# A change to a kernel

A Trainium2 kernel in raw Bass for eight cores. Each change is traced through the code before it is run; then its result is given, and at the end why.

## The inputs

From the reference program:

~~~python
D_MODEL = 1024
BATCH = 16
SEQ = 2048
DEPTH = 1
HEAD_DIM = 64
ATTN_GROUPS = ((128, 1), (512, 4), (2048, 16))
ATTN_WIDTH = 3 * D_MODEL // 4
N_ATTN_HEADS = ATTN_WIDTH // HEAD_DIM
HEADS_PER_GROUP = N_ATTN_HEADS // len(ATTN_GROUPS)
ATTN_OUT_WIDTH = HEADS_PER_GROUP * HEAD_DIM
FOURIER_WIDTH = D_MODEL // 4
FOURIER_GROUPS = 4
FOURIER_GROUP_DIM = FOURIER_WIDTH // FOURIER_GROUPS
ROPE_THETA = 500000.0
ROPE_DIM = HEAD_DIM // 4
MEM_LEN = 256
CROSS_HEADS = 4
CROSS_HEAD_DIM = D_MODEL // CROSS_HEADS
D_FF = 4 * D_MODEL
QUERY_BLOCK = 64
EPS = 1e-6
IN_WIDTH = FOURIER_WIDTH + 3 * ATTN_WIDTH + 2 * D_MODEL
NEG_BIG = -1e30
kernel_name = 'hybrid_fourier_dilated_encoder_block'
def setup_inputs(seed: int = 0) -> dict:
    key = jax.random.key(seed)
    ks = jax.random.split(key, 20)
    f32 = jnp.float32
    def nrm(k, shape, fan_in):
        return jax.random.normal(k, shape, f32) * (fan_in ** -0.5)
    def gain(k, shape):
        return 1.0 + 0.01 * jax.random.normal(k, shape, f32)
    return {
        'x': jax.random.normal(ks[0], (BATCH, SEQ, D_MODEL), f32),
        'mem': jax.random.normal(ks[1], (BATCH, MEM_LEN, D_MODEL), f32),
        'norm_mix': gain(ks[2], (DEPTH, D_MODEL)),
        'w_in': nrm(ks[3], (DEPTH, D_MODEL, IN_WIDTH), D_MODEL),
        'fourier_mix': nrm(ks[4], (DEPTH, FOURIER_GROUPS, FOURIER_GROUP_DIM, FOURIER_GROUP_DIM), FOURIER_GROUP_DIM),
        'w_fourier_branch': nrm(ks[5], (DEPTH, FOURIER_WIDTH, D_MODEL), FOURIER_WIDTH),
        'w_attn_branch': nrm(ks[6], (DEPTH, ATTN_OUT_WIDTH, D_MODEL), ATTN_OUT_WIDTH),
        'w_mix_out': nrm(ks[7], (DEPTH, D_MODEL, D_MODEL), D_MODEL),
        'norm_cross': gain(ks[8], (DEPTH, D_MODEL)),
        'norm_mem': gain(ks[9], (DEPTH, D_MODEL)),
        'w_cq': nrm(ks[10], (DEPTH, D_MODEL, D_MODEL), D_MODEL),
        'w_ckv': nrm(ks[11], (DEPTH, D_MODEL, 2 * D_MODEL), D_MODEL),
        'w_co': nrm(ks[12], (DEPTH, D_MODEL, D_MODEL), D_MODEL),
        'norm_mlp': gain(ks[13], (DEPTH, D_MODEL)),
        'w_up': nrm(ks[14], (DEPTH, D_MODEL, D_FF), D_MODEL),
        'w_down': nrm(ks[15], (DEPTH, D_FF, D_MODEL), D_FF),
        'norm_final': gain(ks[16], (D_MODEL,)),
    }
~~~

## The kernel

This version passes the check below. Parts that the changes do not touch are left out, as marked.

~~~python
import contextlib
import numpy as np
import ml_dtypes
import concourse.bass as bass
import concourse.mybir as mybir
from concourse.bass_utils import run_bass_kernel_spmd
F32 = mybir.dt.float32
BF16 = mybir.dt.bfloat16
AF = mybir.ActivationFunctionType
ALU = mybir.AluOpType
S = 2048
D = 1024
# ... lines 13 to 19 left out
        self.sem = sem
        self.values = values.setdefault(name, {})
        self.n = 0
    def one(self, key):
        self.n += 1
        self.values[key] = self.n
        return 1
# ... lines 27 to 30 left out
    def at(self, key):
        return self.values.get(key, 1)
# ... lines 33 to 36 left out
    def wait_ge(self, sem, value):
        if self.past.get(sem.num, 0) < value:
            self.past[sem.num] = value
            self.e.wait_ge(sem, value)
class Banks:
# ... lines 42 to 45 left out
    def take(self, b, edge, key):
        before = self.ends[b]
        self.ends[b] = (edge, key)
        self.bank[edge.name, key] = b
        return before
    def ring(self, edge, key, lo=0):
        b = lo + self.n[lo] % (8 - lo)
        self.n[lo] += 1
        return b, self.take(b, edge, key)
    def of(self, edge, key):
        return self.bank.get((edge.name, key), 0)
# ... lines 57 to 65 left out
        before = self.ends.get(self.order[i - self.n], self.none) if i >= self.n else self.none
# ... lines 67 to 71 left out
def host_constants():
# ... lines 73 to 87 left out
    first, last = left & (kp >= 64), right & (kp < 64)
    band = np.abs(kp - q) <= 64
# ... lines 90 to 106 left out
    last = np.zeros((128, 512))
    last[0:1] = table(np.cos, 2 * q, np.array([[512]]))
    rows = [table(np.cos, 2 * q, t), last, table(np.cos, 2 * q + 1, t), -table(np.sin, 2 * q, t), -table(np.sin, 2 * q + 1, t + 1)]
# ... lines 110 to 128 left out
CONST_SPECS = [
# ... lines 130 to 132 left out
    ('ropec', [128, S], BF16), ('ropes', [128, S], BF16), ('alt', [128, 1], BF16),
]
W_SPECS = [
    ('norm_mix', [D]), ('w_in', [D, 4608]), ('fourier_mix', [4, 64, 64]), ('w_fourier_branch', [256, D]),
    ('w_attn_branch', [256, D]), ('w_mix_out', [D, D]), ('norm_cross', [D]), ('norm_mem', [D]),
    ('w_cq', [D, D]), ('w_ckv', [D, 2 * D]), ('w_co', [D, D]), ('norm_mlp', [D]),
    ('w_up', [D, 4 * D]), ('w_down', [4 * D, D]), ('norm_final', [D]),
# ... lines 140 to 185 stand in the diff
    dr = {}
    dr['x'] = nc.dram_tensor("x", [nseq, S, D], F32, kind="ExternalInput").ap()
    dr['mem'] = nc.dram_tensor("mem", [nseq, 256, D], F32, kind="ExternalInput").ap()
    for name, shp in W_SPECS:
        dr[name] = nc.dram_tensor(name, shp, F32, kind="ExternalInput").ap()
    for name, shp, dt in CONST_SPECS:
        dr[name] = nc.dram_tensor(name, shp, dt, kind="ExternalInput").ap()
    out_d = nc.dram_tensor("out", [nseq, S, D], F32, kind="ExternalOutput").ap()
    sizes = [('const', 2816), ('memnT', 2048), ('wring', NSLOT * 4096), ('hT', 8 * 2048), ('temps', 4096),
             ('yfT', 2 * 2048), ('ya', 4 * 2048), ('X', 16 * 1024 * 2), ('U', 15360)]
    off, total = {}, 0
    for name, n in sizes:
        off[name] = total
        total += n
    with contextlib.ExitStack() as es:
        A = es.enter_context(nc.sbuf_tensor("arena", [128, total], BF16))
        PSt = es.enter_context(nc.psum_tensor("ps", [128, 8, 512], F32))
# ... lines 203 to 207 left out
        def view(at, size, dt=BF16, pat=None, **kw):
            v = A[:, at:at + size]
            if dt == F32:
                v = v.bitcast(F32)
            return v.rearrange(pat, **kw) if pat else v
        def psf(b):
            return PSt[:, b, :]
# ... lines 215 to 218 left out
        band = view(c0 + 384, 128)
# ... lines 220 to 226 left out
        fm32 = view(c0 + 2432, 256, F32, pat="p (j d) -> p j d", j=2)
        altc = view(c0 + 2688, 2)[:, 0:1]
        memnT = view(off['memnT'], 2048, pat="p (c m) -> p c m", c=8)
        wslots = [view(off['wring'] + i * 4096, 4096, pat="p (a b) -> p a b", a=8) for i in range(NSLOT)]
        hT = view(off['hT'], 8 * 2048, pat="p (c t) -> p c t", c=8)
        xn = [view(off['temps'] + i * 1024, 1024) for i in range(4)]
        yfT = view(off['yfT'], 2 * 2048, pat="p (c t) -> p c t", c=2)
        yaT = view(off['ya'], 4096, pat="p (c t) -> p c t", c=2)
        ropec = view(off['ya'], 2048)
        ropes = view(off['ya'] + 2048, 2048)
# ... lines 237 to 243 stand in the diff
        X0, U0 = off['X'], off['U']
        xres = view(X0, 16 * 2048, F32, pat="p (n d) -> p n d", n=16)
        xin = [[view(o + i * 2048, 2048, F32) for i in range(4)] for o in (X0 + 8192, off['ya'])]
        memst = [view(off['yfT'] + i * 2048, 2048, F32) for i in range(2)]
        u32 = view(X0, 8192, F32, pat="p (c t) -> p c t", c=2)
        Z = view(X0, 17 * 256, pat="p (n z) -> p n z", n=17)
        even = view(X0 + 8192, 4 * 1032, F32, pat="p (c t) -> p c t", c=2)
        odd = view(X0 + 8192 + 4128, 4 * 1032, F32, pat="p (c t) -> p c t", c=2)
# ... lines 252 to 258 left out
        acc = view(X0, 16384, F32, pat="p (h t) -> p h t", h=4)
        sets = [U0, X0 + 16384]
        qT = [view(o, 4096, pat="p (c t) -> p c t", c=2) for o in sets]
        kT = [view(o + 4096, 4352, pat="p (c t) -> p c t", c=2) for o in sets]
        vA = [view(o + 8448, 6528, pat="p (n c e) -> p n c e", n=17, c=2) for o in sets]
# ... lines 264 to 299 left out
        cos_put, sinr_put, qk_put = edge('cos_put'), edge('sinr_put'), edge('qk_put')
        pads_put, v_mm, v_put = edge('pads_put'), edge('v_mm'), edge('v_put')
        s_mm, p_exp, o_mm = edge('s_mm'), edge('p_exp'), edge('o_mm')
        p_mask = {'dve': edge('p_mask_dve'), 'pool': edge('p_mask_pool')}
        o_put = [edge('o_put_act'), edge('o_put_dve'), edge('o_put_dve')]
        den_ln, den_put, ya_put = edge('den_ln'), edge('den_put'), edge('ya_put')
        gate_mm = [edge('gate_mm%d' % i) for i in range(4)]
        tanh_put, branch_put, merged_put = edge('tanh_put'), edge('branch_put'), edge('merged_put')
        mix_mm, x1_put = edge('mix_mm'), edge('x1_put')
        k_mm, k_put, vt_mm, vt_put = edge('k_mm'), edge('k_put'), edge('vt_mm'), edge('vt_put')
# ... lines 310 to 314 left out
        ps = Banks(values, none)
        wp = Pieces(NSLOT, values, ('never', None))
        pe, act, dve, pool, sp = Queue(nc.tensor), Queue(nc.scalar), Queue(nc.vector), Queue(nc.gpsimd), Queue(nc.sync)
        def mm(out, lhsT, rhs, start, stop, shared=False):
            if shared:
                return pe.e.matmul(out, lhsT, rhs, start=start, stop=stop, skip_group_check=True)
# ... lines 321 to 326 stand in the diff
            if which == 'fin':
                return nseq * 50 + s * 16 + t
            return s * 50 + {'x': 0, 'mem': 16, 'cross': 18, 'mlp': 34}[which] + t
        def stat_column(n):
            return n % 32 if n < nseq * 50 else 32 + n % 16
# ... lines 332 to 347 left out
        def pe_channels():
            for i in (4, 5, 6):
                pe.wait_ge(const_in[i].sem, const_in[i].at(0))
            for j in range(2):
                pe.wait_ge(fm_cast.sem, fm_cast.at(j))
                for t, bd in enumerate((bdcos, bdsin)):
# ... lines 354 to 356 left out
                    mm(psf(b)[:, 0:64], bd, fmst[:, j, :], True, True).then_inc(wz_mm.sem, wz_mm.one((j, t)))
# ... lines 358 to 368 left out
        def pe_dft(s):
            pe.wait_ge(wz_put.sem, wz_put.at((1, 1, 1)))
            pe.wait_ge(folds.sem, folds.at((s, 'last')))
# ... lines 372 to 391 left out
            for j in range(2):
                for par, (cos_part, sin_part) in enumerate(((range(0, 5), range(9, 13)), (range(5, 9), range(13, 17)))):
                    for part, put in ((sin_part, sin_put), (cos_part, yf_put)):
# ... lines 395 to 400 left out
                        m.then_inc(dft_read.sem, dft_read.one((s, j, par, put is yf_put)))
        def pe_project(s, g, n, lo):
            w, c, tg = qk_item(g, n)
            i = slot((s, w, g))
            pe.wait_ge(w_in[i].sem, w_in[i].at((s, w, g)))
            b, (e, k) = ps.ring(cos_put, (s, g, n), lo)
            pe.wait_ge(e.sem, e.at(k))
            for dc in range(8):
                m = mm(psf(b), wslots[i][:, dc, c * 128:(c + 1) * 128], hT[:, dc, tg * 512:(tg + 1) * 512], dc == 0, dc == 7)
            m.then_inc(qk_mm.sem, qk_mm.one((s, g, n)))
            wp.end((s, w, g), qk_mm, (s, g, n))
        def pe_permute(s, g, n, lo):
            pe.wait_ge(const_in[2].sem, const_in[2].at(0))
            b, (e, k) = ps.ring(sinr_put, (s, g, n), lo)
# ... lines 415 to 428 stand in the diff
            if s == 0:
                for t in range(4):
                    pe_turn(s, 'x', t)
            for tg in range(NTG):
                pe_u(s, tg)
                for i in range(4):
                    n = tg * 4 + i
                    pe_project(s, 0, n, 0)
                    if n > 0:
# ... lines 438 to 444 stand in the diff
                if t == 0:
                    pe_permute(s, 0, 15, 0)
                if s == 0 and t in (12, 13):
# ... lines 448 to 505 stand in the diff
            m.then_inc(k_mm.sem, k_mm.one((s, fc)))
            wp.end(key, k_mm, (s, fc))
        def pe_memory_value(s, fc):
# ... lines 509 to 515 stand in the diff
            m.then_inc(vt_mm.sem, vt_mm.one((s, fc)))
            wp.end(key, vt_mm, (s, fc))
        def pe_key_weights(s, n):
            half, h, pair = n // 8, n // 2 % 4, n % 2
# ... lines 520 to 522 left out
            b, (e, k) = ps.ring(kw_put, (s, n))
            pe.wait_ge(e.sem, e.at(k))
            pe.wait_ge(k_put.sem, k_put.at((s, 2 * h + 1)))
# ... lines 526 to 531 left out
        def pe_value_weights(s, n):
# ... lines 533 to 538 left out
            pe.wait_ge(vt_put.sem, vt_put.at((s, 2 * h + 1)))
# ... lines 540 to 543 left out
        def pe_gates(s):
# ... lines 545 to 548 left out
            for half in range(2):
                for tg in range(NTG):
                    cols = slice(tg * 512, (tg + 1) * 512)
                    for mc in range(half * 4, half * 4 + 4):
                        part = slice((mc % 4) * 128, (mc % 4 + 1) * 128)
                        for which, name in enumerate('fa'):
                            key = (s, 'g' + name, half)
                            i = slot(key)
                            pe.wait_ge(w_in[i].sem, w_in[i].at(key))
                            b, (e, k) = ps.ring(tanh_put, (s, tg, mc, which))
                            pe.wait_ge(e.sem, e.at(k))
                            for dc in range(8):
# ... lines 561 to 566 stand in the diff
                            m = mm(psf(b), wfb[:, j, mc * 128:(mc + 1) * 128], yfT[:, j, cols], j == 0, j == 1)
                        m.then_inc(gate_mm[2].sem, gate_mm[2].one((s, tg, mc)))
                        b, (e, k) = ps.ring(branch_put, (s, tg, mc, 1))
                        pe.wait_ge(e.sem, e.at(k))
                        pe.wait_ge(ya_put.sem, ya_put.at((s, tg, 1, 1)))
                        for c in range(2):
                            m = mm(psf(b), wab[:, c, mc * 128:(mc + 1) * 128], yaT[:, c, cols], c == 0, c == 1)
                        m.then_inc(gate_mm[3].sem, gate_mm[3].one((s, tg, mc)))
# ... lines 575 to 692 left out
        def staged_free(queue, s, t):
            k = out_sent[t % 2].values
            queue.wait_ge(out_sent[t % 2].sem, k.get((s, t - 2), k.get((s - 1, t + 14), 0)))
        def act_mean(n, xt, out):
# ... lines 697 to 699 left out
            act.e.activation(out=ST[:, 64 + c:65 + c], in_=ST[:, c:c + 1], func=AF.Identity, scale=1.0 / D, bias=negh[:, 1:2]).then_inc(mean_put.sem, mean_put.one(n))
# ... lines 701 to 714 left out
        def act_u(s, tg):
# ... lines 716 to 718 left out
            for j in range(2):
                act.wait_ge(u_mm.sem, u_mm.at((s, tg, j)))
                act.e.activation(out=u32[:, j, tg * 512:(tg + 1) * 512], in_=psf(ps.of(u_put, (s, tg, j))), func=AF.Copy).then_inc(u_put.sem, u_put.one((s, tg, j)))
        def act_dft(s):
            for n in range(1, 9, 2):
                act.wait_ge(z_mm.sem, z_mm.at((s, n)))
                act.e.activation(out=Z[:, 2 * n:2 * n + 2, :], in_=psf(ps.of(z_put[0], (s, n))), func=AF.Copy).then_inc(z_put[0].sem, z_put[0].one((s, n)))
            act.wait_ge(mid_mm.sem, mid_mm.at(s))
            b = ps.of(mid_put, (s, 1))
            for j in range(2):
                act.e.activation(out=yfT[:, j, 1024:1025], in_=psf(b)[:, j:j + 1], func=AF.Copy).then_inc(mid_put.sem, mid_put.one((s, j)))
            for j in range(2):
                for par in range(2):
                    act.wait_ge(dft_read.sem, dft_read.at((s, j, par, False)))
                    if j > 0:
                        act.wait_ge(yf_put.sem, yf_put.at((s, j - 1, par, 1)))
                    act.e.activation(out=tmpB[par], in_=psf(ps.of(sin_put, (s, j, par))), func=AF.Copy).then_inc(sin_put.sem, sin_put.one((s, j, par)))
        def act_project(s, g, n):
            act.wait_ge(qk_mm.sem, qk_mm.at((s, g, n)))
            if n >= 2:
                act.wait_ge(perm_mm.sem, perm_mm.at((s, g, n - 2)))
            act.e.activation(out=cast_of(s, g, n), in_=psf(ps.of(cos_put, (s, g, n))), func=AF.Copy).then_inc(qb_put.sem, qb_put.one((s, g, n)))
# ... lines 741 to 751 stand in the diff
                    act_stats_x(s, t)
            for tg in range(NTG):
                if s == 0 and tg < 3:
                    for i in range(4):
                        act_stats_x(s, tg * 4 + 4 + i)
                act_u(s, tg)
                for i in range(4):
                    act_project(s, 0, tg * 4 + i)
# ... lines 760 to 803 stand in the diff
                act.e.activation(out=rden[c][64:128, :], in_=acc[0:64, 2 * c + 1, cols], func=AF.Ln).then_inc(den_ln.sem, den_ln.one((s, tg, c, 1)))
                act.wait_ge(den_ln.sem, den_ln.at((s, tg, c, 1)))
                act.e.activation(out=rden[c], in_=rden[c], func=AF.Exp, scale=-1.0).then_inc(den_put.sem, den_put.one((s, tg, c)))
        def act_gates(s):
            act_inverse(s, 0)
            for n, (tg, mc) in enumerate(GATE_BLOCKS):
                for which in range(2):
                    act.wait_ge(gate_mm[which].sem, gate_mm[which].at((s, tg, mc)))
                    if n > 0:
                        act.wait_ge(branch_put.sem, branch_put.at((s, *GATE_BLOCKS[n - 1], which)))
                    act.e.activation(out=gt[which], in_=psf(ps.of(tanh_put, (s, tg, mc, which))), func=AF.Tanh, scale=0.5).then_inc(tanh_put.sem, tanh_put.one((s, tg, mc, which)))
                if mc == 1 and tg < 3:
                    act_inverse(s, tg + 1)
        def act_stats_of(s, which, tg, put, last):
            for tt in range(4):
                act.wait_ge(put.sem, put.at(last(tt)))
                act_stats(norm_index(s, which, tg * 4 + tt), xres[:, tg * 4 + tt, :])
        def act_mix(s, tg):
            for tt in range(4):
                t = tg * 4 + tt
                for j in range(2):
                    if tg < 2:
# ... lines 826 to 828 left out
                        src = psf(ps.of(kw_put, (s, n))).rearrange("p (c m) -> p c m", c=2)
                        act.e.activation(out=KW[half][:, 2 * pair:2 * pair + 2, h * 256:(h + 1) * 256], in_=src, func=AF.Copy).then_inc(kw_put.sem, kw_put.one((s, n)))
                    else:
# ... lines 832 to 834 left out
                        act.e.activation(out=VW[mt][:, h, half * 512:(half + 1) * 512], in_=psf(ps.of(vw_put, (s, n))), func=AF.Copy).then_inc(vw_put.sem, vw_put.one((s, n)))
                act.wait_ge(x1_put.sem, x1_put.at((s, tg, tt, 1)))
                act_stats(norm_index(s, 'cross', t), xres[:, t, :])
        def act_cross_scores(s, tg):
            for h in range(4):
                for mt in range(2):
# ... lines 841 to 843 left out
                    act.e.activation(out=PTc[tg % 2][:, 2 * h + mt, :], in_=psf(ps.of(cp_put, (s, tg, h, mt))), func=AF.Exp, scale=1.0 / 16.0).then_inc(cp_put.sem, cp_put.one((s, tg, h, mt)))
                if h > 0:
                    act_cross_inverse(s, tg, h - 1)
        def act_cross_inverse(s, tg, h):
            act.wait_ge(cd_mm.sem, cd_mm.at((s, tg, h)))
            if tg * 4 + h > 1:
                act.wait_ge(pn_put.sem, pn_put.at((s, *divmod(tg * 4 + h - 2, 4))))
            act.e.activation(out=rdc[h % 2], in_=psf(ps.of(cd_ln, (s, tg, h))), func=AF.Ln).then_inc(cd_ln.sem, cd_ln.one((s, tg, h)))
            act.wait_ge(cd_ln.sem, cd_ln.at((s, tg, h)))
            act.e.activation(out=rdc[h % 2], in_=rdc[h % 2], func=AF.Exp, scale=-1.0).then_inc(cd_put.sem, cd_put.one((s, tg, h)))
# ... lines 854 to 919 left out
        def dve_channels():
            dve.wait_ge(setup_done.sem, setup_done.at('wz'))
            for j in range(2):
                for t in range(2):
                    dve.wait_ge(wz_mm.sem, wz_mm.at((j, t)))
                    b = ps.bank.get(('wz', j, t), 0)
                    for g in range(2):
                        rows = slice(g * 64, (g + 1) * 64)
# ... lines 928 to 947 left out
            dve.e.tensor_tensor(SO[:, :, 0:511], fwd, back, ALU.add).then_inc(folds.sem, folds.one((s, 'last')))
        def dve_dft(s):
# ... lines 950 to 954 left out
            for j in range(2):
                for par in range(2):
# ... lines 957 to 959 left out
                    dve.e.tensor_tensor(yfT[:, j, par:1024:2], c, tmpB[par], ALU.add).then_inc(yf_put.sem, yf_put.one((s, j, par, 0)))
                    i0 = 1 - par
                    dst = yfT[:, j, 2046 + par:1024:-2]
                    dve.e.tensor_tensor(dst, c[:, i0:512], tmpB[par][:, i0:512], ALU.subtract).then_inc(yf_put.sem, yf_put.one((s, j, par, 1)))
        def dve_cos(s, g, n):
            tg = qk_item(g, n)[2]
            cols = slice(tg * 512, (tg + 1) * 512)
            dve.wait_ge(rope_in[0].sem, rope_in[0].at(s))
            dve.wait_ge(qb_put.sem, qb_put.at((s, g, n)))
            if n >= 2:
                dve.wait_ge(qk_put.sem, qk_put.at((s, g, n - 2)))
            elif g > 0:
                dve.wait_ge(qk_put.sem, qk_put.at((s, g - 1, 14 + n)))
            dve.e.tensor_tensor(rt[2 * (n % 2)], psf(ps.of(cos_put, (s, g, n))), ropec[:, cols], ALU.mult).then_inc(cos_put.sem, cos_put.one((s, g, n)))
        def dve_sin(s, g, n):
            tg = qk_item(g, n)[2]
            cols = slice(tg * 512, (tg + 1) * 512)
            dve.wait_ge(rope_in[1].sem, rope_in[1].at(s))
            dve.wait_ge(perm_mm.sem, perm_mm.at((s, g, n)))
            dve.e.tensor_tensor(rt[2 * (n % 2) + 1], psf(ps.of(sinr_put, (s, g, n))), ropes[:, cols], ALU.mult).then_inc(sinr_put.sem, sinr_put.one((s, g, n)))
# ... lines 980 to 985 left out
        def dve_first_group(s):
# ... lines 987 to 1003 left out
            dve_sin(s, 0, 15)
# ... lines 1005 to 1007 left out
            if s == 0:
                dve_channels()
                for t in range(2):
                    dve_scale_mem(s, t)
                for t in range(2):
# ... lines 1013 to 1058 stand in the diff
                dve.wait_ge(den_put.sem, den_put.at((s, tg, c)))
                for par in range(2):
                    rows = slice(par * 64, par * 64 + 64)
                    dve.e.tensor_tensor(yaT[rows, c, cols], acc[rows, 2 * c + par, cols], rden[c][rows, :], ALU.mult).then_inc(ya_put.sem, ya_put.one((s, tg, c, par)))
        def dve_gates(s):
            dve_divide(s, 0)
            for n, (tg, mc) in enumerate(GATE_BLOCKS):
                for which in range(2):
                    dve.wait_ge(tanh_put.sem, tanh_put.at((s, tg, mc, which)))
                    dve.wait_ge(gate_mm[2 + which].sem, gate_mm[2 + which].at((s, tg, mc)))
# ... lines 1069 to 1071 left out
                    dve.e.scalar_tensor_tensor(gt[2 + which], gt[which], 1.0, psf(b), ALU.add, ALU.mult).then_inc(branch_put.sem, branch_put.one((s, tg, mc, which)))
                if mc == 1 and tg < 3:
                    dve_divide(s, tg + 1)
        def dve_mix(s, tg):
            for tt in range(4):
                t = tg * 4 + tt
                dve.wait_ge(xr_in[t].sem, xr_in[t].at(s))
                for nh in range(2):
                    dve.wait_ge(mix_mm.sem, mix_mm.at((s, tg, tt, nh)))
                    o = xres[:, t, nh * 512:(nh + 1) * 512]
                    dve.e.scalar_tensor_tensor(o, psf(ps.of(x1_put, (s, tg, tt, nh))), 0.5, o, ALU.mult, ALU.add).then_inc(x1_put.sem, x1_put.one((s, tg, tt, nh)))
# ... lines 1083 to 1088 left out
        def dve_cross_divide(s, tg, h):
            dve.wait_ge(cd_put.sem, cd_put.at((s, tg, h)))
            p = PTc[tg % 2][:, 2 * h:2 * h + 2, :]
            dve.e.tensor_tensor(p, p, rdc[h % 2].unsqueeze(1).to_broadcast([128, 2, 512]), ALU.mult).then_inc(pn_put.sem, pn_put.one((s, tg, h)))
        def dve_cross_out(s, tg):
            for tt in range(4):
                t = tg * 4 + tt
                for nh in range(2):
                    dve.wait_ge(co_mm.sem, co_mm.at((s, tg, tt, nh)))
                    o = xres[:, t, nh * 512:(nh + 1) * 512]
                    dve.e.tensor_tensor(o, psf(ps.of(x2_put, (s, tg, tt, nh))), o, ALU.add).then_inc(x2_put.sem, x2_put.one((s, tg, tt, nh)))
# ... lines 1100 to 1147 left out
        def dve_final(s, t):
# ... lines 1149 to 1152 left out
            dve.e.scalar_tensor_tensor(ostage[t % 2], xres[:, t, :], ST[:, 128 + c:129 + c], gfin, ALU.mult, ALU.mult).then_inc(out_put.sem, out_put.one((s, t)))
# ... lines 1154 to 1171 left out
        def piece(key, src):
            i, (e, k) = wp.put(key)
            pool.wait_ge(edges[e].sem, edges[e].at(k))
            pool.e.dma_start(out=wslots[i][:, :, 0:src.shape[-1]], in_=src).then_inc(w_in[i].sem, w_in[i].dma(key))
        def columns(name, c, n):
            return dr[name][:, c:c + n].rearrange("(k p) j -> p k j", p=128)
        def gate_piece(s, name, half):
            base = 2560 if name == 'f' else 3584
            piece((s, 'g' + name, half), columns('w_in', base + half * 512, 512))
# ... lines 1181 to 1184 left out
        def pool_rope(s, g, n):
            dil = DILATIONS[g]
            w, c, tg = qk_item(g, n)
            dst = qT[g % 2][:, c, :] if w == 'q' else kT[g % 2][:, c, 64:2112]
            nj = 512 // dil
            o = dst.rearrange("p (r j) -> p r j", r=dil)[:, :, tg * nj:(tg + 1) * nj]
            i1 = rt[2 * (n % 2)].rearrange("p (j r) -> p r j", r=dil)
            i2 = rt[2 * (n % 2) + 1].rearrange("p (j r) -> p r j", r=dil)
            pool.wait_ge(sinr_put.sem, sinr_put.at((s, g, n)))
            pool.e.tensor_tensor(o, i1, i2, ALU.add).then_inc(qk_put.sem, qk_put.one((s, g, n)))
        def pool_pads(s, i):
            pool.e.memset(kT[i][:, :, 0:64], 0.0).then_inc(pads_put.sem, pads_put.one((s, i, 0)))
            pool.e.memset(kT[i][:, :, 2112:2176], 0.0).then_inc(pads_put.sem, pads_put.one((s, i, 1)))
            pool.e.memset(vA[i][:, 0:17:16, :, :], 0.0).then_inc(pads_put.sem, pads_put.one((s, i, 3)))
# ... lines 1199 to 1232 stand in the diff
                    pool.wait_ge(branch_put.sem, branch_put.at((s, tg, mc, 1)))
                    pool.e.tensor_tensor(merged[tg][:, mc, :], gt[2], gt[3], ALU.add).then_inc(merged_put.sem, merged_put.one((s, tg, mc)))
        def pool_mlp(s):
            def up(p, tg):
                for fc in range(8):
                    n = (p * 4 + tg) * 8 + fc
                    pool.wait_ge(relu_put.sem, relu_put.at((s, p, tg, fc)))
                    pool.e.tensor_tensor(a2T[tg % 2][:, fc, :], rl[n % 2], rl[n % 2], ALU.mult).then_inc(a2_put.sem, a2_put.one((s, p, tg, fc)))
# ... lines 1241 to 1427 left out
~~~

## The check

Each version is built for the chip and then run in the instruction-level simulator with its race detector on. The run must end, and the outputs must be finite and agree with the reference within bounds. A version can fail by a data race, a semaphore race, a deadlock, NaN or inf, wrong values, a read of memory that it has not written, or a refusal by the build. The simulator fills memory that was never written with NaN and refuses most reads of bytes that still belong to an earlier tile.

## Change 1, to the kernel above

~~~diff
--- before.py
+++ after.py
@@ -140,46 +140,40 @@
 ]
 GAINS = {'norm_mix': 0, 'norm_cross': 1, 'norm_mem': 2, 'norm_mlp': 3}
 DILATIONS = (1, 4, 16)
-def visits_of(g):
+def steps_of(g):
     out = []
-    if g == 2:
-        for c in range(2):
-            for i in range(4):
-                for par in range(2):
-                    parts = [(4 * i + j, 4 * i + j, 1, j * 128) for j in range(4)]
-                    out.append(dict(c=c, par=par, i=i, parts=parts, first=True, last=True, job=len(out), mask=None))
-        return out
     for c in range(2):
         for i in range(4):
-            for par in range(2):
-                job = len(out) // 2
-                edge_mask = 1024 if g == 1 else (0, 256, 256, 512)[i]
-                outer = [(4 * i, 4 * i, 1, 0), (4 * i + 1, 4 * i, 2, 128), (4 * i + 4, 4 * i + 3, 1, 384)]
-                inner = [(4 * i + 2, 4 * i + 1, 2, 0), (4 * i + 3, 4 * i + 2, 2, 256)]
-                out.append(dict(c=c, par=par, i=i, parts=outer, first=True, last=False, job=job, mask=edge_mask))
-                out.append(dict(c=c, par=par, i=i, parts=inner, first=False, last=True, job=job, mask=128))
+            job = c * 4 + i
+            if g == 2:
+                parts = [(4 * i + j, 4 * i + j, 1, j * 128) for j in range(4)]
+                out.append(dict(c=c, i=i, parts=parts, first=True, last=True, job=job, mask=None))
+                continue
+            edge_mask = 1024 if g == 1 else (0, 256, 256, 512)[i]
+            outer = [(4 * i, 4 * i, 1, 0), (4 * i + 1, 4 * i, 2, 128), (4 * i + 4, 4 * i + 3, 1, 384)]
+            inner = [(4 * i + 2, 4 * i + 1, 2, 0), (4 * i + 3, 4 * i + 2, 2, 256)]
+            out.append(dict(c=c, i=i, parts=outer, first=True, last=False, job=job, mask=edge_mask))
+            out.append(dict(c=c, i=i, parts=inner, first=False, last=True, job=job, mask=128))
     return out
 def key_tiles_of(g):
     dil = DILATIONS[g]
     L = S // dil
     if g == 2:
-        return [[(r, dil, 128, 0)] for r in range(dil)]
+        return [([(r, dil, 128)], [(r, slice(0, 128))]) for r in range(dil)]
+    def run(a):
+        r, j = divmod(a, L)
+        return r + dil * j
     out = []
-    for t in range(17):
-        lo, hi = 128 * t - 64, 128 * t + 64
-        tile = []
-        for a, b in ((lo, lo + 64), (lo + 64, hi)):
-            if 0 <= a < S:
-                r, j = divmod(a, L)
-                tile.append((r + dil * j, dil, 64, a - lo))
-        if len(tile) == 2 and tile[0][0] + 64 * dil == tile[1][0]:
-            tile = [(tile[0][0], dil, 128, 0)]
-        out.append(tile)
+    for t in range(1, 16):
+        a, b = run(128 * t - 64), run(128 * t)
+        runs = [(a, dil, 128)] if b == a + 64 * dil else [(a, dil, 64), (b, dil, 64)]
+        out.append((runs, [(t, slice(0, 128))]))
+    out.append(([(run(S - 64), dil, 64), (0, dil, 64)], [(16, slice(0, 64)), (0, slice(64, 128))]))
     return out
-VISITS = [visits_of(g) for g in range(3)]
+STEPS = [steps_of(g) for g in range(3)]
+ALL_STEPS = [(g, n) for g in range(3) for n in range(len(STEPS[g]))]
 KEY_TILES = [key_tiles_of(g) for g in range(3)]
 GATE_BLOCKS = [(tg, mc) for half in range(2) for tg in range(NTG) for mc in range(half * 4, half * 4 + 4)]
-LAG = 2
 NSLOT = 5
 def emit(nseq, values):
     nc = bass.Bass("TRN2", target_bir_lowering=False)
@@ -237,7 +231,7 @@
         rt = [view(off['ya'] + 4096 + i * 1024, 1024, F32) for i in range(4)]
         KT = view(off['ya'] + 4096, 2048, pat="p (c m) -> p c m", c=8)
         VT = view(off['ya'] + 6144, 2048, pat="p (c m) -> p c m", c=8)
-        PT = [view(off['temps'] + i * 512, 512) for i in range(4)]
+        PT = [view(off['temps'] + i * 1024, 1024, pat="p (h q) -> p h q", h=2) for i in range(2)]
         qb = [[view(o + i * 512, 512) for i in range(2)] for o in (off['X'] + 29504, off['temps'] + 2048)]
         mask1 = view(off['temps'] + 3072, 512)
         rden = [view(off['temps'] + 2048 + i * 1024, 1024, F32) for i in range(2)]
@@ -321,6 +315,11 @@
             return pe.e.matmul(out, lhsT, rhs, start=start, stop=stop)
         def slot(key):
             return wp.slot.get(key, 0)
+        def weights_of(g, n):
+            return PT[ALL_STEPS.index((g, n)) % 2]
+        def step_before(g, n, k=1):
+            i = ALL_STEPS.index((g, n)) - k
+            return ALL_STEPS[i] if i >= 0 else None
         def masker(g, n):
             return 'pool' if g == 2 or g == 1 and n % 2 == 1 else 'dve'
         def norm_index(s, which, t):
@@ -415,14 +414,21 @@
             pe.wait_ge(e.sem, e.at(k))
             pe.wait_ge(qb_put.sem, qb_put.at((s, g, n)))
             mm(psf(b), perm, cast_of(s, g, n), True, True).then_inc(perm_mm.sem, perm_mm.one((s, g, n)))
+        def key_columns(dc, runs):
+            a, step, count = runs[0]
+            if len(runs) == 1:
+                return hT[:, dc, bass.ds(a, count, step=step)]
+            b = runs[1][0]
+            o = off['hT'] + dc * 2048 + b
+            two = view(o, 2 * (a - b), pat="p (h c) -> p h c", h=2)
+            return two[:, ::-1, 0:(count - 1) * step + 1:step]
         def pe_values(s, g, t, lo):
             i = slot((s, 'v', g))
             pe.wait_ge(w_in[i].sem, w_in[i].at((s, 'v', g)))
             b, (e, k) = ps.ring(v_put, (s, g, t), lo)
             pe.wait_ge(e.sem, e.at(k))
-            for at, step, count, row in KEY_TILES[g][t]:
-                for dc in range(8):
-                    m = mm(PSt[row:row + count, b, 0:256], hT[:, dc, bass.ds(at, count, step=step)], wslots[i][:, dc, 0:256], dc == 0, dc == 7, count < 128)
+            for dc in range(8):
+                m = mm(psf(b)[:, 0:256], key_columns(dc, KEY_TILES[g][t][0]), wslots[i][:, dc, 0:256], dc == 0, dc == 7)
             m.then_inc(v_mm.sem, v_mm.one((s, g, t)))
             wp.end((s, 'v', g), v_mm, (s, g, t))
         def pe_first_group(s):
@@ -438,7 +444,7 @@
                         pe_permute(s, 0, n - 1, 0)
                     if s == 0 and tg < 3:
                         pe_turn(s, 'x', n + 4)
-            for t in range(17):
+            for t in range(16):
                 pe_values(s, 0, t, 0)
                 if s == 0 and t == 3:
                     pe_channels()
@@ -448,58 +454,61 @@
                     pe_turn(s, 'mem', t - 12)
             pe_dft(s)
         def pe_scores(s, g, n):
-            v = VISITS[g][n]
-            b = n % 2
-            e, k = ps.take(b, p_exp, (s, g, n))
-            pe.wait_ge(e.sem, e.at(k))
+            v = STEPS[g][n]
+            for par in range(2):
+                e, k = ps.take(par, p_exp, (s, g, n))
+                pe.wait_ge(e.sem, e.at(k))
+            pe.wait_ge(pads_put.sem, pads_put.at((s, g % 2)))
             pe.wait_ge(qk_put.sem, qk_put.at((s, g, 11 if g > 0 and v['c'] == 0 else 15)))
-            rows = slice(v['par'] * 64, v['par'] * 64 + 64)
             for t, blk, nb, col in v['parts']:
                 at = t * 128 + (64 if g == 2 else 0)
-                m = mm(psf(b)[:, col:col + nb * 128], kT[g % 2][rows, v['c'], at:at + 128], qT[g % 2][rows, v['c'], blk * 128:(blk + nb) * 128],
-                       col == 0, col + nb * 128 == 512, True)
-            m.then_inc(s_mm.sem, s_mm.one((s, g, n)))
+                for par in range(2):
+                    rows = slice(par * 64, par * 64 + 64)
+                    m = mm(psf(par)[:, col:col + nb * 128], kT[g % 2][rows, v['c'], at:at + 128], qT[g % 2][rows, v['c'], blk * 128:(blk + nb) * 128],
+                           col == 0, col + nb * 128 == 512, True)
+                    if col + nb * 128 == 512:
+                        m.then_inc(s_mm.sem, s_mm.one((s, g, n, par)))
         def pe_weigh(s, g, n):
-            v = VISITS[g][n]
-            b = 2 + v['job'] % 2
-            if v['first']:
-                e, k = ps.take(b, o_put[g], (s, g, v['job']))
-                pe.wait_ge(e.sem, e.at(k))
-            pe.wait_ge(v_put.sem, v_put.at((s, g, len(KEY_TILES[g]) - 1)))
+            v = STEPS[g][n]
+            pe.wait_ge(v_put.sem, v_put.at((s, g, 15)))
             masked = p_mask[masker(g, n)]
             pe.wait_ge(masked.sem, masked.at((s, g, n)))
             last = v['parts'][-1]
-            for part in v['parts']:
-                t, blk, nb, col = part
-                o = (blk - 4 * v['i']) * 128
-                m = mm(psf(b)[:, o:o + nb * 128], vA[g % 2][:, t, v['c'], v['par'] * 64:v['par'] * 64 + 128], PT[n % 4][:, col:col + nb * 128],
-                       v['first'] and col == 0, v['last'] and part == last, True)
-            m.then_inc(o_mm.sem, o_mm.one((s, g, n)))
+            for par in range(2):
+                b = 2 + par + (2 * (n % 2) if g == 2 else 0)
+                if v['first']:
+                    e, k = ps.take(b, o_put[g], (s, g, v['job'], par))
+                    pe.wait_ge(e.sem, e.at(k))
+                for part in v['parts']:
+                    t, blk, nb, col = part
+                    o = (blk - 4 * v['i']) * 128
+                    m = mm(psf(b)[:, o:o + nb * 128], vA[g % 2][:, t, v['c'], par * 64:par * 64 + 128], weights_of(g, n)[:, par, col:col + nb * 128],
+                           v['first'] and col == 0, v['last'] and part == last, True)
+                m.then_inc(o_mm.sem, o_mm.one((s, g, n, par)))
         def pe_attend(s, g):
-            nv = len(VISITS[g])
-            pe.wait_ge(pads_put.sem, pads_put.at((s, g % 2)))
-            for n in range(nv):
+            for n in range(len(STEPS[g])):
+                ahead = step_before(g, n)
                 pe_scores(s, g, n)
-                if g < 2 and n % 2 == 0:
-                    pe_project(s, g + 1, n // 2, 4)
-                elif g < 2:
-                    pe_values(s, g + 1, n // 2, 4)
-                    if n == 31 and g == 0:
-                        pe_values(s, g + 1, 16, 4)
-                    pe_permute(s, g + 1, n // 2, 4)
-                elif n < 8:
-                    pe_memory_key(s, n)
+                if g < 2:
+                    pe_project(s, g + 1, n, 4)
+                elif n < 4:
+                    pe_memory_key(s, 2 * n)
                 else:
-                    pe_memory_value(s, n - 8)
-                if n >= LAG:
-                    pe_weigh(s, g, n - LAG)
-            for n in range(nv - LAG, nv):
-                pe_weigh(s, g, n)
+                    pe_memory_value(s, 2 * n - 8)
+                if ahead:
+                    pe_weigh(s, *ahead)
+                if g < 2:
+                    pe_values(s, g + 1, n, 4)
+                    pe_permute(s, g + 1, n, 4)
+                elif n < 4:
+                    pe_memory_key(s, 2 * n + 1)
+                else:
+                    pe_memory_value(s, 2 * n - 7)
         def pe_memory_key(s, fc):
             key = (s, 'ck', fc // 4)
             i = slot(key)
             pe.wait_ge(w_in[i].sem, w_in[i].at(key))
-            b, (e, k) = ps.ring(k_put, (s, fc), 4)
+            b, (e, k) = ps.ring(k_put, (s, fc), 6)
             pe.wait_ge(e.sem, e.at(k))
             for dc in range(8):
                 m = mm(psf(b)[:, 0:256], wslots[i][:, dc, (fc % 4) * 128:(fc % 4 + 1) * 128], memnT[:, dc, :], dc == 0, dc == 7)
@@ -509,7 +518,7 @@
             key = (s, 'cv', fc // 4)
             i = slot(key)
             pe.wait_ge(w_in[i].sem, w_in[i].at(key))
-            b, (e, k) = ps.ring(vt_put, (s, fc), 4)
+            b, (e, k) = ps.ring(vt_put, (s, fc), 6)
             pe.wait_ge(e.sem, e.at(k))
             for dc in range(8):
                 m = mm(psf(b)[:, 0:256], wslots[i][:, dc, (fc % 4) * 128:(fc % 4 + 1) * 128], memnT[:, dc, :], dc == 0, dc == 7)
@@ -561,6 +570,8 @@
                                 m = mm(psf(b), wslots[i][:, dc, part], hT[:, dc, cols], dc == 0, dc == 7)
                             m.then_inc(gate_mm[which].sem, gate_mm[which].one((s, tg, mc)))
                             wp.end(key, gate_mm[which], (s, tg, mc))
+                            if (tg, mc, which) == (0, 0, 0):
+                                pe_weigh(s, *ALL_STEPS[-1])
                         b, (e, k) = ps.ring(branch_put, (s, tg, mc, 0))
                         pe.wait_ge(e.sem, e.at(k))
                         for j in range(2):
@@ -741,11 +752,10 @@
         def act_values(s, g, t):
             act.wait_ge(pads_put.sem, pads_put.at((s, g % 2)))
             act.wait_ge(v_mm.sem, v_mm.at((s, g, t)))
-            runs = KEY_TILES[g][t]
-            rows = slice(runs[0][3], runs[-1][3] + runs[-1][2])
-            i = PSt[rows, ps.of(v_put, (s, g, t)), 0:256].rearrange("p (c h e) -> p c h e", c=2, h=2)
-            o = vA[g % 2][rows, t, :, :].rearrange("p c (h e) -> p c h e", e=64)[:, :, 0:3:2, :]
-            act.e.activation(out=o, in_=i, func=AF.Copy).then_inc(v_put.sem, v_put.one((s, g, t)))
+            for tile, rows in KEY_TILES[g][t][1]:
+                i = PSt[rows, ps.of(v_put, (s, g, t)), 0:256].rearrange("p (c h e) -> p c h e", c=2, h=2)
+                o = vA[g % 2][rows, tile, :, :].rearrange("p c (h e) -> p c h e", e=64)[:, :, 0:3:2, :]
+                act.e.activation(out=o, in_=i, func=AF.Copy).then_inc(v_put.sem, v_put.one((s, g, t)))
         def act_first_group(s):
             if s == 0:
                 for t in range(4):
@@ -760,44 +770,44 @@
             if s == 0:
                 for t in range(2):
                     act_stats_mem(s, t)
-            for t in range(17):
+            for t in range(16):
                 act_values(s, 0, t)
             act_dft(s)
         def act_collect(s, n):
-            v = VISITS[0][n]
-            if v['last']:
-                act.wait_ge(o_mm.sem, o_mm.at((s, 0, n)))
-                key = (s, 0, v['job'])
-                dst = acc[:, 2 * v['c'] + v['par'], v['i'] * 512:(v['i'] + 1) * 512]
+            v = STEPS[0][n]
+            for par in range(2 if v['last'] else 0):
+                act.wait_ge(o_mm.sem, o_mm.at((s, 0, n, par)))
+                key = (s, 0, v['job'], par)
+                dst = acc[:, 2 * v['c'] + par, v['i'] * 512:(v['i'] + 1) * 512]
                 act.e.activation(out=dst, in_=psf(ps.of(o_put[0], key)), func=AF.Copy).then_inc(o_put[0].sem, o_put[0].one(key))
+        def act_memory(s, n):
+            if n < 8:
+                act.wait_ge(k_mm.sem, k_mm.at((s, n)))
+                act.e.activation(out=KT[:, n, :], in_=psf(ps.of(k_put, (s, n)))[:, 0:256], func=AF.Copy).then_inc(k_put.sem, k_put.one((s, n)))
+            else:
+                act.wait_ge(vt_mm.sem, vt_mm.at((s, n - 8)))
+                act.e.activation(out=VT[:, n - 8, :], in_=psf(ps.of(vt_put, (s, n - 8)))[:, 0:256], func=AF.Copy).then_inc(vt_put.sem, vt_put.one((s, n - 8)))
         def act_attend(s, g):
-            nv = len(VISITS[g])
-            for n in range(nv):
-                if g == 0 and n >= LAG + 1:
-                    act_collect(s, n - LAG - 1)
-                act.wait_ge(s_mm.sem, s_mm.at((s, g, n)))
-                if n >= 4:
-                    act.wait_ge(o_mm.sem, o_mm.at((s, g, n - 4)))
-                act.e.activation(out=PT[n % 4], in_=psf(ps.of(p_exp, (s, g, n))), func=AF.Exp, scale=0.125).then_inc(p_exp.sem, p_exp.one((s, g, n)))
-                if g < 2 and n % 2 == 0:
-                    act_project(s, g + 1, n // 2)
-                elif g < 2:
-                    act_values(s, g + 1, n // 2)
-                    if n == 31 and g == 0:
-                        act_values(s, g + 1, 16)
-                elif n < 8:
-                    act.wait_ge(k_mm.sem, k_mm.at((s, n)))
-                    act.e.activation(out=KT[:, n, :], in_=psf(ps.of(k_put, (s, n)))[:, 0:256], func=AF.Copy).then_inc(k_put.sem, k_put.one((s, n)))
+            for n in range(len(STEPS[g])):
+                ahead, reader = step_before(g, n), step_before(g, n, 2)
+                act.wait_ge(s_mm.sem, s_mm.at((s, g, n, 1)))
+                if reader:
+                    act.wait_ge(o_mm.sem, o_mm.at((s, *reader, 1)))
+                act.e.activation(out=weights_of(g, n), in_=PSt[:, 0:2, :], func=AF.Exp, scale=0.125).then_inc(p_exp.sem, p_exp.one((s, g, n)))
+                if g < 2:
+                    act_project(s, g + 1, n)
                 else:
-                    act.wait_ge(vt_mm.sem, vt_mm.at((s, n - 8)))
-                    act.e.activation(out=VT[:, n - 8, :], in_=psf(ps.of(vt_put, (s, n - 8)))[:, 0:256], func=AF.Copy).then_inc(vt_put.sem, vt_put.one((s, n - 8)))
-            if g == 0:
-                for n in range(nv - LAG - 1, nv):
-                    act_collect(s, n)
+                    act_memory(s, 2 * n)
+                if ahead and ahead[0] == 0:
+                    act_collect(s, ahead[1])
+                if g < 2:
+                    act_values(s, g + 1, n)
+                else:
+                    act_memory(s, 2 * n + 1)
         def act_inverse(s, tg):
             cols = slice(tg * 512, (tg + 1) * 512)
             for c in range(2):
-                act.wait_ge(o_put[2].sem, o_put[2].at((s, 2, 8 * c + 7)))
+                act.wait_ge(o_put[2].sem, o_put[2].at((s, 2, 4 * c + 3, 1)))
                 if tg > 0:
                     act.wait_ge(ya_put.sem, ya_put.at((s, tg - 1, c, 1)))
                 act.e.activation(out=rden[c][0:64, :], in_=acc[64:128, 2 * c, cols], func=AF.Ln).then_inc(den_ln.sem, den_ln.one((s, tg, c, 0)))
@@ -1013,46 +1023,43 @@
                     dve_turned_mem(s, t)
             dve_dft(s)
         def masked(queue, s, g, n):
-            v = VISITS[g][n]
+            v = STEPS[g][n]
             queue.wait_ge(p_exp.sem, p_exp.at((s, g, n)))
-            p = PT[n % 4]
+            p = weights_of(g, n)
             if g == 2:
-                p = p.rearrange("p (j q) -> p j q", j=4)
-                return queue.e.tensor_tensor(p, p, band.unsqueeze(1).to_broadcast([128, 4, 128]), ALU.mult)
+                p = p.rearrange("p h (j q) -> p (h j) q", j=4)
+                return queue.e.tensor_tensor(p, p, band.unsqueeze(1).to_broadcast([128, 8, 128]), ALU.mult)
             queue.wait_ge(mask_in[0].sem, mask_in[0].at(s))
             queue.wait_ge(mask_in[1].sem, mask_in[1].at(s))
             mk = mask1 if v['mask'] == 1024 else mask0[:, v['mask']:v['mask'] + 512]
-            return queue.e.tensor_tensor(p, p, mk, ALU.mult)
+            return queue.e.tensor_tensor(p, p, mk.unsqueeze(1).to_broadcast([128, 2, 512]), ALU.mult)
         def dve_collect(s, g, n):
-            v = VISITS[g][n]
-            if not v['last']:
-                return
-            dve.wait_ge(o_mm.sem, o_mm.at((s, g, n)))
-            key = (s, g, v['job'])
-            src = psf(ps.of(o_put[g], key))
-            dst = acc[:, 2 * v['c'] + v['par'], :]
-            if g == 1:
-                dst = dst[:, bass.ds(v['i'], 512, step=4)]
-            else:
-                src = src.rearrange("p (j q) -> p j q", j=4)
-                dst = dst.rearrange("p (q r) -> p r q", r=16)[:, 4 * v['i']:4 * v['i'] + 4, :]
-            dve.e.tensor_tensor(dst, src, dst, ALU.add).then_inc(o_put[g].sem, o_put[g].one(key))
+            v = STEPS[g][n]
+            for par in range(2 if v['last'] else 0):
+                dve.wait_ge(o_put[g - 1].sem, o_put[g - 1].at((s, g - 1, 7, 1)))
+                dve.wait_ge(o_mm.sem, o_mm.at((s, g, n, par)))
+                key = (s, g, v['job'], par)
+                src = psf(ps.of(o_put[g], key))
+                dst = acc[:, 2 * v['c'] + par, :]
+                if g == 1:
+                    dst = dst[:, bass.ds(v['i'], 512, step=4)]
+                else:
+                    src = src.rearrange("p (j q) -> p j q", j=4)
+                    dst = dst.rearrange("p (q r) -> p r q", r=16)[:, 4 * v['i']:4 * v['i'] + 4, :]
+                dve.e.tensor_tensor(dst, src, dst, ALU.add).then_inc(o_put[g].sem, o_put[g].one(key))
         def dve_attend(s, g):
-            nv = len(VISITS[g])
-            if g > 0:
-                dve.wait_ge(o_put[g - 1].sem, o_put[g - 1].at((s, g - 1, 15)))
-            for n in range(nv):
+            for n in range(len(STEPS[g])):
+                ahead = step_before(g, n)
                 if masker(g, n) == 'dve':
                     masked(dve, s, g, n).then_inc(p_mask['dve'].sem, p_mask['dve'].one((s, g, n)))
-                if g > 0 and n >= LAG + 1:
-                    dve_collect(s, g, n - LAG - 1)
-                if g < 2 and n % 2 == 0:
-                    dve_cos(s, g + 1, n // 2)
-                elif g < 2:
-                    dve_sin(s, g + 1, n // 2)
-            if g > 0:
-                for n in range(nv - LAG - 1, nv):
-                    dve_collect(s, g, n)
+                if g < 2:
+                    dve_cos(s, g + 1, n)
+                if ahead and ahead[0] > 0:
+                    dve_collect(s, *ahead)
+                if g < 2:
+                    dve_sin(s, g + 1, n)
+            if g == 2:
+                dve_collect(s, *ALL_STEPS[-1])
         def dve_divide(s, tg):
             cols = slice(tg * 512, (tg + 1) * 512)
             for c in range(2):
@@ -1199,34 +1206,35 @@
             pool.wait_ge(pads_put.sem, pads_put.at((s, i, 3)))
             pool.e.memset(vA[i][:, :, :, 64:128], 1.0).then_inc(pads_put.sem, pads_put.one((s, i)))
         def pool_attend(s, g):
-            nv = len(VISITS[g])
             if g == 0:
                 piece((s, 'q', 2), columns('w_in', 256 + 2 * 256, 256))
                 piece((s, 'k', 2), columns('w_in', 1024 + 2 * 256, 256))
             if g == 1:
                 piece((s, 'ck', 0), columns('w_ckv', 0, 512))
                 piece((s, 'ck', 1), columns('w_ckv', 512, 512))
-            for n in range(nv):
+            for n in range(len(STEPS[g])):
+                if g < 2 and n > 0:
+                    pool_rope(s, g + 1, n - 1)
                 if masker(g, n) == 'pool':
                     masked(pool, s, g, n).then_inc(p_mask['pool'].sem, p_mask['pool'].one((s, g, n)))
-                if g < 2 and n % 2 == 1:
-                    pool_rope(s, g + 1, n // 2)
-                if (g, n) == (0, 19):
+                if (g, n) == (0, 9):
                     piece((s, 'v', 2), columns('w_in', 1792 + 2 * 256, 256))
-                if (g, n) == (1, 19):
+                if (g, n) == (1, 9):
                     piece((s, 'cv', 0), columns('w_ckv', 1024, 512))
-                if (g, n) == (2, 1):
+                if (g, n) == (2, 0):
                     piece((s, 'cv', 1), columns('w_ckv', 1536, 512))
                     gate_piece(s, 'f', 0)
-                    pool.wait_ge(o_mm.sem, o_mm.at((s, 1, 31)))
+                    pool.wait_ge(o_mm.sem, o_mm.at((s, 1, 15, 1)))
                     pool.e.dma_start(out=wfb, in_=dr['w_fourier_branch'].rearrange("(k p) j -> p k j", p=128)).then_inc(wfb_in.sem, wfb_in.dma(s))
                     pool.e.dma_start(out=wab, in_=dr['w_attn_branch'].rearrange("(k p) j -> p k j", p=128)).then_inc(wab_in.sem, wab_in.dma(s))
+                if (g, n) == (2, 2):
+                    gate_piece(s, 'a', 0)
+                if (g, n) == (2, 4):
+                    gate_piece(s, 'f', 1)
                 if (g, n) == (2, 6):
-                    gate_piece(s, 'a', 0)
-                if (g, n) == (2, 10):
-                    gate_piece(s, 'f', 1)
-                if (g, n) == (2, 14):
                     gate_piece(s, 'a', 1)
+            if g < 2:
+                pool_rope(s, g + 1, 15)
         def pool_gates(s, half):
             for tg in range(NTG):
                 for mc in range(half * 4, half * 4 + 4):
~~~

### Trace

1. Hunks in order.
 - `visits_of` becomes `steps_of`: both heads of a pair in one step, 16 steps for g=0 and g=1, 8 for g=2. `key_tiles_of` gives 16 value products instead of 17.
 - `PT` becomes 2 × 1024 elements. `weights_of`, `step_before` and `key_columns` are new. `pe_values` reads a two-run stationary operand.
 - `pe_scores` uses banks 0 and 1 for the two heads. `pe_weigh` uses banks 2 and 3, and for g=2 banks 2 to 5. The lag becomes one step and crosses groups.
 - The memory rings start at `lo` 6. The last weigh moves behind the first gate product.
 - ACT: `act_values`, `act_collect`, `act_memory`, `act_attend`. DVE: masks over both heads, collects per head. Pool: rope moves to the next trip, and pieces and waits are renumbered.

2. `key_columns`. For g=1, t=4: a = run(448) = 1792 and b = run(512) = 1. The view starts at column 1 with halves of 1791; reversed, it reads 1792 + 4k, then 1 + 4k. 63·4+1 = 253 fits in 1791. The last product has a=1984, b=0 for g=0 and a=1795, b=0 for g=1. For dc=7 the view reaches past hT but the accessed columns do not. The order matches rows 0:64 then 64:128, and the partition dimension stays at 128.

3. Tiles. The last product goes to tile 16 rows 0:64 and tile 0 rows 64:128, as the old row offsets did. `v_put.one` runs twice under (s,g,15), so the stored value is the later one. Bank reuse and `pe_weigh` therefore wait for both copies. Closed.

4. PT reuse. 2 × 1024 elements cover the same 2048. Exp of a step waits `o_mm` of the step two before, head 1, which shares its buffer. TensorE matmuls complete in order, so head 0 is covered. One exp reads `PSt[:, 0:2, :]`, waiting `s_mm` of head 1, again the later one. Scores of the next step take both banks and wait `p_exp`. Closed.

5. Output banks. Weigh (0,15) runs in trip (1,0). `act_collect` of (0,15) precedes `act_values(s,2,0)`, so vA[0] is free when it is overwritten. Weigh (1,0) waits `o_put[0]` of job 7, collected in that same ACT trip. In g=2, banks 4 and 5 come through `take`, which returns the former end. Masks for g=2 have shape [128, 8, 128] on both sides.

6. Middle trip n=9, g=0. Pool does rope(8), which waits `sinr_put` from DVE trip 8. DVE cos(9) waits `qk_put` of item 7, roped in Pool trip 8. PE weigh(8) waits the DVE mask of trip 8. No cycle here.

7. Seam between g=1 and g=2: does anything else live where the rope temporaries live? `rt` is at ya+4096, 1024 elements each: rt[0] at 4096 to 5119, rt[1] from 5120, rt[2] from 6144. `KT` is at ya+4096 for 2048 elements, so `KT[:, 0, :]` covers 4096 to 4351, inside rt[0]. `VT` lies over rt[2] and rt[3].

8. Last readers of rt[0]. `pool_rope(s, 2, 14)` reads `rt[2 * (n % 2)]` = rt[0], and signals `qk_put` (2,14). In the new Pool order it runs in trip (1,15), then `masked` (1,15), then rope(15).

9. First writer of KT: ACT trip (2,0). Its waits are `s_mm` (2,0,1), `o_mm` (1,14,1), then `k_mm` (s,0). Does one of these imply `qk_put` (2,14)?
 - `s_mm` (2,0): PE waits `qk_put` only to item 11, since c=0, plus `p_exp` (1,15), ACT's own, and the old pads.
 - `o_mm` (1,14): `masker(1,14)` is DVE. The newest Pool mask behind it is (1,13), which follows rope(12) only.
 - `k_mm` (0): PE waits the ck weights, whose DMA Pool issued at the start of g=1, and bank 6. The `lo`=4 ring makes 96 takes per sequence; item 94 is values (2,15), bank 6, whose end is `v_put` (2,15), ACT's own. Thus no Pool edge.
 - Permute(2,15) waits `qb_put` (15) and bank 7, whose end is item 91, `v_put` (2,14). Project(2,15) waits bank 5, item 89, `sinr_put` (2,13).
 - DVE cos(15) waits `qk_put` (13), and nothing on DVE in g=1 waits for item 14.

10. The mask that could carry the edge is (1,15), on Pool, after rope(14). Its PE wait is in weigh (1,15). In `pe_attend`, trip (2,0) issues scores(2,0), then `pe_memory_key(s, 0)`, then `pe_weigh(s, *ahead)`. So `k_mm` (0) is raised before PE has waited for that mask. `act_memory(s, 0)` writes KT[:,0,:] with no order against Pool's read of rt[0] in rope(14).

11. Comparison with the earlier order: all weighs of g=1 were flushed before g=2, so visit 31's Pool mask, behind rope(14) at visit 29, preceded the first key product. The changed lag removes precisely that edge. KT chunk 1 is still ordered, since `pe_memory_key(s, 1)` follows weigh (1,15). Chunks 4 to 7 and VT come behind g=2 masks, which Pool issues after rope(15).

12. Gates. Weigh (2,7) takes banks 4 and 5 after the first gate product took a `lo`=0 ring bank. If that bank were 4 or 5, PE would wait `tanh_put`, which sits behind `act_inverse`, which waits `o_put[2]` job 7 from that same weigh: a cycle. The ring count depends on omitted lines (turns, channels, transform). For the second sequence it may land on bank 4, but this is undecided on the printed lines and comes later than step 10.

13. Ring with `lo` 6 indexes `self.n[6]`; the initialiser is omitted, so nothing is concluded. The wfb/wab loads wait `o_mm` (1,15,1), the last read of the odd set.

14. Weighing: the unordered pair ACT write KT[:,0,:] against Pool read rt[0] is structural, in the first sequence at the g=1 to g=2 seam. The possible gate cycle comes later. The forecast is a data race.

Verdict before the run: it fails with a data race (chance of passing: 12 in 100).

### Result

The version was refused by the build.

~~~text
AssertionError: matmul: the stationary operand (lhsT) lowers to [[106240, 128], [-1984, 2], [1, 64]], which must be a [K, M] pattern with exactly one free dimension (got 3 dims including the partition dim); slice or rearrange lhsT so its free dims merge (the compiler back end: "RHS AP can only have one free dimension")
  line 696, in pe_program: pe_first_group(s)
  line 448, in pe_first_group: pe_values(s, 0, t, 0)
  line 431, in pe_values: m = mm(psf(b)[:, 0:256], key_columns(dc, KEY_TILES[g][t][0]), wslots[i][:, dc, 0:256], dc == 0, dc == 7)
  line 315, in mm: return pe.e.matmul(out, lhsT, rhs, start=start, stop=stop)
~~~

## Trying a fix

The message rejects `lhsT` because [-1984, 2] and [1, 64] are two free dimensions beside the partition entry [106240, 128]. The call is `pe_values(s, 0, t, 0)`. Group 0 has only one two-run product, t=15, with a=1984 and b=0, so step 2 checked the columns but not the operand's shape. `key_columns` set it off; group 1 repeats it at t=4, 8, 12 and 15. Those runs never merge, so each needs its own product into rows 0:64 or 64:128, as before the change. `KEY_TILES` keeps 16 items, and the reads in `act_values` stay. Behind this refusal, step 10's race stands: `act_memory(s, 0)` writes over rt[0] without waiting for rope (2,14). ACT must wait for that `qk_put` count, which leaves the new lag alone.

~~~diff
--- before.py
+++ after.py
@@ -415,12 +415,4 @@
             pe.wait_ge(qb_put.sem, qb_put.at((s, g, n)))
             mm(psf(b), perm, cast_of(s, g, n), True, True).then_inc(perm_mm.sem, perm_mm.one((s, g, n)))
-        def key_columns(dc, runs):
-            a, step, count = runs[0]
-            if len(runs) == 1:
-                return hT[:, dc, bass.ds(a, count, step=step)]
-            b = runs[1][0]
-            o = off['hT'] + dc * 2048 + b
-            two = view(o, 2 * (a - b), pat="p (h c) -> p h c", h=2)
-            return two[:, ::-1, 0:(count - 1) * step + 1:step]
         def pe_values(s, g, t, lo):
             i = slot((s, 'v', g))
@@ -428,6 +420,7 @@
             b, (e, k) = ps.ring(v_put, (s, g, t), lo)
             pe.wait_ge(e.sem, e.at(k))
-            for dc in range(8):
-                m = mm(psf(b)[:, 0:256], key_columns(dc, KEY_TILES[g][t][0]), wslots[i][:, dc, 0:256], dc == 0, dc == 7)
+            for h, (at, step, count) in enumerate(KEY_TILES[g][t][0]):
+                for dc in range(8):
+                    m = mm(PSt[h * 64:h * 64 + count, b, 0:256], hT[:, dc, bass.ds(at, count, step=step)], wslots[i][:, dc, 0:256], dc == 0, dc == 7, count < 128)
             m.then_inc(v_mm.sem, v_mm.one((s, g, t)))
             wp.end((s, 'v', g), v_mm, (s, g, t))
@@ -783,4 +776,5 @@
         def act_memory(s, n):
             if n < 8:
+                act.wait_ge(qk_put.sem, qk_put.at((s, 2, 14)))
                 act.wait_ge(k_mm.sem, k_mm.at((s, n)))
                 act.e.activation(out=KT[:, n, :], in_=psf(ps.of(k_put, (s, n)))[:, 0:256], func=AF.Copy).then_inc(k_put.sem, k_put.one((s, n)))
~~~

Each stationary operand again has one strided free dimension, and the two halves write different quadrants, so neither start flag clears the other's bits. `v_mm` rides on the last half, behind the first. The added wait needs only Pool's trip (1,15), which depends on DVE and PE trip 14, so it closes no cycle. Two risks remain: `self.n[6]` rests on a left-out initialiser, and the gate product may take bank 4 or 5 ahead of weigh (2,7). Chance of passing: 50 in 100.

The patched version deadlocked.

~~~text
DeadlockException: Deadlock detected!
simulate(): machine quiescent with 5 timeline(s) still parked — deadlock:
  Core 0: ACT waits for DVE, DVE waits for PE, PE waits for ACT.
  Core 0: ACT is stuck at I-15438 (EventSemaphore, just before kernel.py:807): o_put_dve (Sem190) is 62 and must be >= 64. DVE I-18401 (TensorTensor, kernel.py:1043) would add 1, but comes 1 instruction after I-18400, where DVE is stuck; 1 more instruction would add to it.
  Core 0: DVE is stuck at I-18400 (EventSemaphore, just before kernel.py:1043): o_mm (Sem186) is 158 and must be >= 159. PE I-8784 (Matmult, kernel.py:314) would add 1, but comes 4 instructions after I-8780, where PE is stuck; 1 more instruction would add to it.
[cut]
~~~

### A second try, on top of the first

The run shows that the refusal is gone and that a fault it hid, step 12's cycle, now appears; no race is printed. One sequence raises `o_mm` 80 times and `o_put_dve` 32 times. So 159 and 64 are weigh (2,7), head 0, and the last collect of the second sequence. PE stands four instructions before that head's fourth product, hence at the wait of `take` for bank 4. The first gate product likely drew that bank: its `tanh_put` waits behind `act_inverse`, which needs the 64. The message is cut before PE's own line. The gate product issued ahead of the weigh must avoid banks 4 and 5. Drawing it from banks 6 and 7 keeps the change's order, which moving the weigh forward would lose; advancing `ps.n[0]` leaves every later bank unchanged.

~~~diff
--- before.py
+++ after.py
@@ -558,5 +558,5 @@
                             i = slot(key)
                             pe.wait_ge(w_in[i].sem, w_in[i].at(key))
-                            b, (e, k) = ps.ring(tanh_put, (s, tg, mc, which))
+                            b, (e, k) = ps.ring(tanh_put, (s, tg, mc, which), 6 if (tg, mc, which) == (0, 0, 0) else 0)
                             pe.wait_ge(e.sem, e.at(k))
                             for dc in range(8):
@@ -566,4 +566,5 @@
                             if (tg, mc, which) == (0, 0, 0):
                                 pe_weigh(s, *ALL_STEPS[-1])
+                                ps.n[0] += 1
                         b, (e, k) = ps.ring(branch_put, (s, tg, mc, 0))
                         pe.wait_ge(e.sem, e.at(k))
~~~

Banks 6 and 7 end with `vt_put`, which ACT raises without this weigh, so the gate product starts and weigh (2,7) then waits only for collect (2,5) and its mask. Later draws of banks 6 and 7 may wait for `tanh_put`, but the weigh is issued by then. The memory ring starts on bank 7 in the second sequence, whose ends ACT and DVE clear. A cycle or race in the second sequence's unseen phases remains possible. Chance of passing: 77 in 100.

The patched version passed the check.

The run confirms the five hunks of the two patches together; the patched version was not run on a chip. The patch cures the refusal and the deadlock; no run tested the `qk_put` wait alone. It gives up the fused product for two-run items. Two corrections. `pe_values` counts from 0, so group 1 meets the form at t = 3, 7, 11 and 15. "leaves every later bank unchanged" holds for the `lo` 0 ring; the second sequence's memory draws swap 6 and 7. That the first gate product of the second sequence drew bank 4 rests on ring takes in left-out lines; it is inferred from the message's counts and from the run that passed.

## Why change 1 failed

The rule on `lhsT` comes from the message. The older loop, `for at, step, count, row in KEY_TILES[g][t]`, kept to it with separate matmuls for each run. The Trainium skill's PSUM page makes accumulation groups in different quadrants independent. For the deadlock: an engine must not wait for a bank whose release depends on work that stands later in its own queue.

On a chip. The build refuses this version, so no program exists and nothing reaches a chip.

The trace in hindsight. Step 2 went wrong by what it left out; its sums hold. It worked out "1792 + 4k, then 1 + 4k" and checked bounds, row order and partitions. It assumed that the slice `two[:, ::-1, 0:(count - 1) * step + 1:step]` was a legal stationary operand. Counting its dimensions would have shown partition, halves and columns, against one free dimension in the operand that it replaced.

Step 9 placed the first key product in bank 6 and step 13 then concluded nothing about `self.n[6]`; only the first needs that start value. Steps 9 to 11 named a KT against rt[0] race. Their reasoning recounts correctly, but no run tested it: the first version was refused, and both later ones have the `qk_put` wait. Step 12 was borne out: its cycle appeared in the second sequence, as it had allowed. Step 14 weighed the race and the cycle, but both stood behind the refusal, so its forecast of a data race was wrong.

To carry over. When a change gives a matmul's stationary operand a new view, write out its [step, count] pairs for each kind of tile, the wrap-around tile included, and check that the free dimensions merge into one, before tracing any ordering.
